# A change to a kernel

A Trainium2 kernel in Tile. Each change is traced through the code before it is run; then its result is given, and at the end why.

## The inputs

From the reference program:

~~~python
D_MODEL = 1024
BATCH = 1
SEQ = 512
DEPTH = 1
GRID_W = 64
HEAD_DIM = 64
NA_HEADS = 8
NA_KH_MAX = 8
NA_KW = 16
NA_QBLK = 16
NA_BAND = 2 * NA_KW
NA_W = NA_HEADS * HEAD_DIM
GQA_HEADS = 8
GQA_KV_HEADS = 2
GQA_QBLK = 128
ROPE_THETA = 10000.0
GQA_Q_W = GQA_HEADS * HEAD_DIM
GQA_KV_W = GQA_KV_HEADS * HEAD_DIM
MEM_TOKENS = 256
MEM_HEADS = 4
MEM_HEAD_DIM = 128
MEM_W = MEM_HEADS * MEM_HEAD_DIM
N_BRANCH = 3
BRANCH_WIDTH = 512
GATE_W = N_BRANCH * D_MODEL
IN_W = 3 * NA_W + GQA_Q_W + 2 * GQA_KV_W + MEM_W + GATE_W
N_EXPERTS = 16
EC_CAPACITY_FACTOR = 2
D_FF_EXPERT = 1024
LN_EPS = 1e-5
RMS_EPS = 1e-6
DN_ALPHA = (2 * DEPTH) ** 0.25
DN_BETA = (8 * DEPTH) ** -0.25
NEG_INF = -1e30
kernel_name = "hybrid_natten_gqa_mem_ec_moe_deepnorm"
_drawn_inputs = setup_inputs
def setup_inputs(seed: int = 0) -> dict:
    key = jax.random.key(seed)
    ks = jax.random.split(key, 20)
    def nrm(k, shape, scale):
        return jax.random.normal(k, shape, jnp.float32) * scale
    return {
        "x": nrm(ks[0], (BATCH, SEQ, D_MODEL), 1.0),
        "mem": nrm(ks[1], (BATCH, MEM_TOKENS, D_MODEL), 1.0),
        "w_in": nrm(ks[2], (DEPTH, D_MODEL, IN_W), D_MODEL ** -0.5),
        "b_gate": nrm(ks[3], (DEPTH, GATE_W), 0.1),
        "na_rpb": nrm(ks[4], (DEPTH, NA_HEADS, 2 * NA_KH_MAX - 1, 2 * NA_KW - 1), 0.05),
        "gqa_q_gain": 1.0 + nrm(ks[5], (DEPTH, HEAD_DIM), 0.1),
        "gqa_k_gain": 1.0 + nrm(ks[6], (DEPTH, HEAD_DIM), 0.1),
        "w_mem_kv": nrm(ks[7], (DEPTH, D_MODEL, 2 * MEM_W), D_MODEL ** -0.5),
        "w_branch": nrm(ks[8], (DEPTH, N_BRANCH, BRANCH_WIDTH, D_MODEL), BRANCH_WIDTH ** -0.5),
        "w_out": nrm(ks[9], (DEPTH, D_MODEL, D_MODEL), D_MODEL ** -0.5 * DN_BETA),
        "ln1_g": 1.0 + nrm(ks[10], (DEPTH, D_MODEL), 0.1),
        "ln1_b": nrm(ks[11], (DEPTH, D_MODEL), 0.02),
        "w_router": nrm(ks[12], (DEPTH, D_MODEL, N_EXPERTS), D_MODEL ** -0.5),
        "w_gate_up": nrm(ks[13], (DEPTH, N_EXPERTS, D_MODEL, 2 * D_FF_EXPERT), D_MODEL ** -0.5),
        "w_down": nrm(ks[14], (DEPTH, N_EXPERTS, D_FF_EXPERT, D_MODEL), D_FF_EXPERT ** -0.5 * DN_BETA),
        "ln2_g": 1.0 + nrm(ks[15], (DEPTH, D_MODEL), 0.1),
        "ln2_b": nrm(ks[16], (DEPTH, D_MODEL), 0.02),
    }
def setup_inputs(seed=0):
    import zlib
    import numpy as np
    out = dict(_drawn_inputs(seed))
    spreads = {}
    factors = {'b_gate': 8.0,
     'na_rpb': 26.693,
     'gqa_q_gain': 8.0,
     'gqa_k_gain': 8.0,
     'ln1_b': 2.799,
     'ln2_b': 2.869}
    for name, (base, spread) in spreads.items():
        noise = np.random.default_rng([zlib.crc32(name.encode()), seed]).standard_normal(out[name].shape)
        drawn = base * np.exp(spread * noise) if base else spread * noise
        out[name] = __import__('jax').numpy.asarray(drawn.astype(out[name].dtype))
    for name, factor in factors.items():
        out[name] = (out[name] * factor).astype(out[name].dtype)
    return out
~~~

## The kernel

This version passes the check below. Parts that the changes do not touch are left out, as marked.

~~~python
import math
from contextlib import ExitStack
import concourse.bass as bass
import concourse.tile as tile
from concourse import mybir
from concourse.masks import make_identity
from concourse._compat import with_exitstack
F32 = mybir.dt.float32
F32R = mybir.dt.float32r
F16 = mybir.dt.float16
I32 = mybir.dt.int32
AF = mybir.ActivationFunctionType
# ... lines 13 to 15 left out
P = 128
D = 1024
S = 512
KD = 8
NT = 4
NEXP = 16
CAP = 64
# ... lines 23 to 33 left out
STAY = ("Ma", "Mb", "hi", "t", "tmp", "oh", "lo", "G1a", "G1b")
# ... lines 35 to 38 left out
LAST_ROWS = "bf"
# ... lines 40 to 47 left out
def expert_order():
    order = []
    for e in range(NEXP):
# ... lines 51 to 54 left out
        order += [("gu", e, k) for k in range(lead, KD)]
# ... lines 56 to 82 left out
def layer_kernel(ctx: ExitStack, tc: tile.TileContext, xt, xn, first0, wu, bgate, rpb, gains, wrt,
# ... lines 84 to 89 left out
    cp = ctx.enter_context(tc.tile_pool(name="cp", bufs=1))
# ... lines 91 to 93 left out
    mp = mixers.enter_context(tc.tile_pool(name="mp", bufs=1, reuse_waits="tile"))
    ps = ctx.enter_context(tc.tile_pool(name="ps", bufs=1, space=PSUM))
    ctx.enter_context(tc.manual_schedule())
    def R(tag, shape, name, dt=F32, bufs=None):
        return pools.get(tag, rp if tag in STAY else mp).tile(shape, dt, name=name, tag=tag, bufs=bufs)
# ... lines 99 to 101 left out
    PS_BUFS = {"mm": 3, "S0": 1, "S1": 1, "T0": 1, "T1": 1, "Y": 1}
# ... lines 103 to 113 left out
    def RH(tag, name, dt=F32R):
        return Halves(*(R(tag + c, [P, 4, S], name + c, dt) for c in "ab"))
    turn = {"S": 0, "T": 0}
    def PB(tag, name, shape=(P, 512), ix=None):
        if tag in turn:
            if ix is None:
                ix = turn[tag]
                turn[tag] = 1 - ix
            tag += str(ix)
        return ps.tile(list(shape), F32, name=name, tag=tag, bufs=PS_BUFS[tag])
    def small(shape, name, dt=F32, bufs=2):
        return sp.tile(shape, dt, name=name, tag=name, bufs=bufs)
    def hi_lo(hi, lo, src):
        nc.scalar.copy(hi, src)
        nc.vector.tensor_tensor(lo, src, hi.bitcast(F32), op=ALU.subtract)
# ... lines 129 to 144 left out
    def hi_tile(i):
        return R(("hi", "hiB", "hi3")[i % 3], [P, 1024], f"whi{i}", F32R)
    class Stream:
# ... lines 148 to 167 left out
        def _split(self):
# ... lines 169 to 172 left out
            if i in HOMES:
                both = R(HOMES[i], [P, 2, 1024], f"whl{i}", F32R)
                hi, lo = both[:, 0], both[:, 1]
            else:
                hi = hi_tile(i)
                lo = lo_tile(i)
            hi_lo(hi, lo, raw)
            self.hl[i] = (hi, lo)
# ... lines 181 to 196 left out
    after = {}
    ws = Stream()
    fr = [R(t, [P, 2, 768], f"first{j}") for j, t in enumerate(("A2", "Ma"))]
    fh = [R(t, [P, 2, 768], f"firsth{j}", F32R) for j, t in enumerate(("A3", "E0"))]
    fl = [R(t, [P, 2, 768], f"firstl{j}", F32R) for j, t in enumerate(("A4", "Mb"))]
# ... lines 202 to 212 left out
    xr = [R("A0", [P, 4, S], "xr0"), R("A1", [P, 4, S], "xr1")]
# ... lines 214 to 246 left out
    table = cp.tile([P, CAP + 48], F32, name="iota_t")
    iota_t, minus_half = table[:, :CAP], table[:, CAP:CAP + NT]
    nc.gpsimd.memset(minus_half, -0.5)
    nc.sync.dma_start(iota_t, iota)
    lnT = cp.tile([P, 5, KD], F32, name="lnT")
    nc.sync.dma_start(lnT[:, :2], lnt)
    gT = cp.tile([P, KD], F32, name="gT")
    nc.gpsimd.tensor_scalar(gT, lnT[:, 0], 1.0 / X_SCALE, None, op0=ALU.mult)
    def t_piece(acc, whi, wlo, rh, rl, nk):
        for k in range(nk):
            w_h, w_l = whi(k), wlo(k)
            nc.tensor.matmul(acc, w_h, rh[:, k], start=(k == 0), stop=False)
            nc.tensor.matmul(acc, w_h, rl[:, k], start=False, stop=False)
            nc.tensor.matmul(acc, w_l, rh[:, k], start=False, stop=(k == nk - 1))
    def t_unit(acc, u, rh, rl):
        h = u[0].rearrange("p (k c) -> p k c", k=KD)
        lo = u[1].rearrange("p (k c) -> p k c", k=KD)
        t_piece(acc, lambda k: h[:, k], lambda k: lo[:, k], rh, rl, KD)
    def n_chunk(acc, us, ah, al, m, hooks={}):
        c = slice(m * P, (m + 1) * P)
        for k in range(KD):
# ... lines 268 to 272 left out
            nc.tensor.matmul(acc, al[:, k, c], h, start=False, stop=(k == KD - 1))
    def first_unit(acc):
        for i in range(4):
            ks = (2 * i, 2 * i + 1)
            for k in ks:
                nc.tensor.matmul(acc, first_part(fh, k, 512, P), memh[:, k], start=(k == 0), stop=False)
            for k in ks:
                nc.tensor.matmul(acc, first_part(fh, k, 512, P), meml[:, k], start=False, stop=False)
                nc.tensor.matmul(acc, first_part(fl, k, 512, P), memh[:, k], start=False, stop=(k == KD - 1))
# ... lines 282 to 285 left out
    def g_mem():
# ... lines 287 to 290 left out
        qm = [R(t, [P, 4, S], f"qmT{t}", F32R) for t in ("A2", "Ma")]
        ST.update(mkT=mk, mv=mv, qmT=qm)
        def k_item(h):
            u, = ws.take()
            ws.prefetch()
            acc = PB("mm", f"mk{h}")
# ... lines 297 to 304 left out
        def q_item(h):
            u, = ws.take()
            ws.prefetch()
            acc = PB("mm", f"qm{h}")
            t_unit(acc, u, xh, xl)
            yield
            nc.scalar.activation(qm[0][:, h], acc, AF.Copy, scale=1.0 / math.sqrt(128.0))
            nc.vector.scalar_tensor_tensor(qm[1][:, h], acc, 1.0 / math.sqrt(128.0), qm[0][:, h].bitcast(F32),
                                           op0=ALU.mult, op1=ALU.subtract)
        def v_item(q):
            us = ws.take(2)
            for m in range(2):
                acc = PB("mm", f"mv{q}{m}")
# ... lines 318 to 332 left out
    def rope_stages(q, zs, nh, which):
# ... lines 334 to 347 left out
        def s3():
            nc.vector.tensor_tensor(z, z, rs[:, :, None].to_broadcast([P, n, 64]), op=ALU.mult)
            nc.vector.tensor_tensor(z, z, gain_t[:, which, None, :].to_broadcast([P, n, 64]), op=ALU.mult)
        def s4(part):
# ... lines 352 to 355 left out
            cb = csn_t[:, :, 0, None, :].to_broadcast([P, NT, nh, 32])
            sb = csn_t[:, :, 1, None, :].to_broadcast([P, NT, nh, 32])
            if part == 0:
# ... lines 359 to 361 left out
            else:
                for i, op in enumerate((ALU.subtract, ALU.add)):
                    nc.vector.tensor_tensor(d2[:, :, :, :, i], t2[:, :, :, :, i], u2[:, :, :, :, i], op=op)
        s4a, s4b = (lambda: s4(0)), (lambda: s4(1))
        def heads_T(pair):
            tp = PB("mm", f"rT{q}{pair}", (P, NT, P))
# ... lines 368 to 394 left out
    def g_gqa():
        kk = R("A7", [P, 4, S], "kk", F32R)
        b1t = R("B1", [P, 2, 1024], "vgt")
        vg = b1t[:, 0, :512].rearrange("p (m f) -> p m f", m=NT)
        ST.update(khh=kk[:, 0:2], klo=kk[:, 2:4], vg=vg, qs=(R("A4", [P, 4, S], "qs0", F32R), R("A8", [P, 4, S], "qs1", F32R)),
                  rope=(R("VS", [P, 1024], "ropesq"), b1t[:, 1]), zr=R("B0", [P, 2, 1024], "ropeout"))
        for q in range(3):
            us = ws.take(2)
            zs = ST["A5" if q % 2 else "A6"][:, 1, :512 if q == 0 else 1024].rearrange("p (m c) -> p m c", m=NT)
            for m in range(NT):
                acc = PB("mm", f"gq{q}{m}")
# ... lines 406 to 414 left out
    def g_na_v():
        v = R("B0", [P, NT, S], "v_na")
        ST["v_na"] = v
        us = ws.take(4)
        for m in range(NT):
            acc = PB("mm", f"nv{m}")
            c = slice(m * P, (m + 1) * P)
            for k in range(KD):
# ... lines 423 to 425 left out
                nc.tensor.matmul(acc, xl[:, k, c], h, start=False, stop=(k == KD - 1))
# ... lines 427 to 431 left out
        vs = R("VS", [P, 3, S], "v_shift")
# ... lines 433 to 435 left out
    def gate_piece(g, j, dst):
        u, = ws.take()
        ws.prefetch()
        acc = PB("mm", f"gate{g}{j}")
        t_unit(acc, u, xh, xl)
        return lambda: nc.scalar.activation(dst, acc, AF.Tanh, bias=bg_t[:, g * 8 + j:g * 8 + j + 1], scale=0.5)
    def proj_piece(u, jj, yh, yl, nm):
        acc = PB("mm", nm)
# ... lines 444 to 447 left out
    def g_branch(g, first, pre=None):
        if first:
            ST["macc"] = RH("M", "macc", F32)
        macc = ST["macc"]
        for jp in range(4):
            th = []
            for jj in range(2):
                t = hm[:, :S] if jj else R("t", [P, S], f"th{g}{jp}{jj}")
# ... lines 456 to 461 left out
            for jj in range(2):
# ... lines 463 to 465 left out
                if first:
                    nc.vector.scalar_tensor_tensor(macc[:, j], th[jj], 1.0, acc, op0=ALU.add, op1=ALU.mult)
                else:
                    tmp = R("tmp", [P, S], f"tm{g}{j}", bufs=2)
# ... lines 470 to 473 left out
    def g_na_qk(hp):
        if hp == 0:
            ST["nqk"] = R("A0", [P, 4, S], "nqk", F32R)
            ST["nklo"] = R("A1", [P, 2, S], "nklo", F32R)
        st, klo = ST["nqk"], ST["nklo"]
        for i in range(2):
            u, = ws.take()
            ws.prefetch()
            acc = PB("mm", f"nqk{hp}{i}")
            t_unit(acc, u, xh, xl)
            yield
            for h in range(2):
# ... lines 486 to 488 left out
                if i == 0:
                    q = st[:, h]
                    nc.scalar.activation(q[hb:hb + 64], src, AF.Copy, scale=0.125)
# ... lines 492 to 499 left out
    def g_na_gates():
        sg = [R("A4", [P, 4, S], "sg0"), R("A7", [P, 4, S], "sg1")]
# ... lines 502 to 511 left out
    class MemUnit:
# ... lines 513 to 515 left out
        def S(self):
            self.s = PB("S", f"ms{self.hp}{self.m}", (P, 2, 256))
# ... lines 518 to 524 left out
        def soft(self):
# ... lines 526 to 529 left out
            for h in range(2):
                nc.scalar.activation(self.p[:, h], self.s[:, h], AF.Exp, bias=nm[:, h:h + 1],
# ... lines 532 to 552 left out
    class GqaUnit:
# ... lines 554 to 556 left out
        def S(self):
            self.s = []
            for h in range(2):
# ... lines 560 to 562 left out
                s = PB("S", f"gs{self.hp}{self.m}{h}")
# ... lines 564 to 566 left out
        def soft(self):
# ... lines 568 to 570 left out
            for h in range(2):
                nc.vector.tensor_reduce(nm[:, h:h + 1], self.s[h], axis=AX.X, op=ALU.max, negate=True)
                nc.scalar.activation(self.p[:, h], self.s[h], AF.Exp, bias=nm[:, h:h + 1],
# ... lines 574 to 587 left out
        def PV(self, group):
            self.y = PB("Y", f"gy{self.hp}{self.m}")
            kvh = self.hp // 2
            for j, u in enumerate(group):
# ... lines 592 to 601 left out
    def na_bias(hp):
# ... lines 603 to 610 left out
        for ty in range(3):
            for h in range(2):
                nc.gpsimd.tensor_tensor(
                    bm[:, h, ty].rearrange("p (b r c) -> p r b c", b=4, r=8),
                    bf[:, h, :, 16 - 8 * ty:48 - 8 * ty].rearrange("p r (b c) -> p r b c", b=4),
                    mask_t[:, ty, None, :].to_broadcast([P, 8, 32]).rearrange("p r (b c) -> p r b c", b=4),
                    op=ALU.add)
        ST[f"bm{hp}"] = bm
    class NaUnit:
# ... lines 620 to 624 left out
        def S(self):
            self.s = [PB("S", f"ns{self.id}{h}", (P, 2, 256)) for h in range(2)]
# ... lines 627 to 634 left out
        def soft(self):
# ... lines 636 to 639 left out
            for h in range(2):
                nc.vector.tensor_tensor(self.p[:, h], self.s[h], bm[:, h, self.cp2:self.cp2 + 2], op=ALU.add)
                nc.vector.tensor_reduce(nm[:, h], self.p[:, h], axis=AX.X, op=ALU.max, negate=True)
                for i in range(2):
                    nc.scalar.activation(self.p[:, h, i], self.p[:, h, i], AF.Exp, bias=nm[:, h, i:i + 1],
# ... lines 645 to 682 left out
    class Attn:
        def __init__(self):
            self.units = []
            self.last = None
# ... lines 687 to 689 left out
        def step(self):
            u = self.units.pop(0) if self.units else None
            a, b = self.last, self.ready
# ... lines 693 to 696 left out
            if u:
                u.S()
# ... lines 699 to 715 left out
            self.last = u
# ... lines 717 to 730 left out
    class Ring:
# ... lines 732 to 743 left out
        def group(self, groups, limit):
            self.limit = limit
            self.pairs = {t: (f"W{PAIRS.index(g[:2])}", 2048 * len(g), 2048 * j) for g in groups for j, t in enumerate(g)}
# ... lines 747 to 760 left out
        def load(self):
# ... lines 762 to 768 left out
            if parted:
                t = [R(g, [P, D], f"{name}_{j}") for j, g in enumerate(PAIRED[tags[0]])]
# ... lines 771 to 778 left out
            for j, tag in enumerate(tags):
# ... lines 780 to 799 left out
    ST["y2"] = (R("A0", [P, 4, S], "ymh", F32R), R("A1", [P, 4, S], "yml", F32R))
    at.add([MemUnit(hp, m) for hp in range(2) for m in range(NT)])
# ... lines 802 to 804 left out
    ST["y1"] = (R("A2", [P, 4, S], "ygh", F32R), R("A3", [P, 4, S], "ygl", F32R))
    at.add([GqaUnit(hp, m) for hp in range(4) for m in range(NT)])
# ... lines 807 to 811 left out
    at.add([NaUnit(0, i) for i in range(2)])
    dump("vg", ST["vg"]); dump("v_na", ST["v_na"])
    dump("ygh", ST["y1"][0].bitcast(F32))
    ST["y0"] = (R("A5", [P, 4, S], "ynh", F32R), R("A6", [P, 4, S], "ynl", F32R))
# ... lines 816 to 824 left out
    aff, pos = (cp.tile([P, NT, NEXP], F32, name=n) for n in ("aff", "pos"))
# ... lines 826 to 848 left out
    def router_scale():
        nc.vector.tensor_reduce(fold, ident.rearrange("p (j e) -> p e j", e=32)[:, :NEXP], axis=AX.X, op=ALU.add)
        for i, w in enumerate((wg_t, wb_t)):
            nc.vector.tensor_tensor(w, wr_t, lnT[:, i, :, None].to_broadcast([P, KD, NEXP]), op=ALU.mult)
            nc.vector.tensor_reduce(wsum[:, i], w.rearrange("p k e -> p e k"), axis=AX.X, op=ALU.add)
    def router_sums():
        wps.append(PB("mm", "wps")[:, :2 * NEXP])
        nc.tensor.matmul(wps[0], ones_f, wsum.rearrange("p a e -> p (a e)"), start=True, stop=True)
    def router_centre():
        nc.vector.tensor_copy(rb, wps[0][:, NEXP:])
        nc.vector.scalar_tensor_tensor(wg_g[:, :, :NEXP], wps[0][:, None, :NEXP].to_broadcast([P, KD, NEXP]), -1.0 / D, wg_t,
# ... lines 860 to 865 left out
    mhl = [R(t, [P, 2, KD, P], f"mhl{m}", F32R) for m, t in enumerate(("G0a", "G0b", "G1a", "G1b"))]
    macc = ST["macc"]
    def g_na_proj():
        for jp in range(4):
            u, = ws.take()
            ws.prefetch()
            for jj in range(2):
# ... lines 873 to 875 left out
                tmp = R("tmp", [P, S], f"tm0{j}", bufs=2)
# ... lines 877 to 882 left out
    tri_t = R("oh", [P, 3, P], "tri_t", F16)
# ... lines 884 to 890 left out
    for i, f in enumerate((lambda: load_x1(0), lambda: load_x1(1), lambda: ring.more(8), lambda: ring.more(9),
# ... lines 892 to 910 left out
    lgT.update({(m, 4): rt[:, r:r + 2].rearrange("p a b -> p (a b)") for m, r in enumerate((0, 2, 12))})
    def r_groups(m, k0):
        gp = PB("mm", f"lgt{m}{k0}")[:, :P]
# ... lines 914 to 916 left out
    def r_fold(m):
        LG[m] = PB("mm", f"lg{m}")
        for k0 in (0, 4):
            nc.tensor.matmul(LG[m][:, :NEXP], lgT[m, k0], fold, start=(k0 == 0), stop=(k0 == 4))
    def r_rest(m, k0, n):
        if k0 == 4:
            LG[m] = PB("mm", f"lg{m}")
# ... lines 924 to 930 left out
    def row_scale(ms, nq):
        c = slice(ms[0], ms[-1] + 1)
        for m in ms:
# ... lines 934 to 938 left out
    def affinity(ms):
        ex = {m: LG[m][:, NEXP:2 * NEXP] for m in ms}
        for m in ms:
            nc.vector.scalar_tensor_tensor(lgA[:, m], LG.pop(m)[:, :NEXP], rs_y[:, m:m + 1], rb, op0=ALU.mult,
                                           op1=ALU.add)
        c = slice(ms[0], ms[-1] + 1)
        nc.vector.tensor_reduce(nmx[:, c], lgA[:, c], axis=AX.X, op=ALU.max, negate=True)
        for m in ms:
            nc.scalar.activation(ex[m], lgA[:, m], AF.Exp, bias=nmx[:, m:m + 1], accum_out=sme[:, m:m + 1])
        yield
        nc.vector.reciprocal(rce[:, c], sme[:, c])
        for m in ms:
            nc.vector.scalar_tensor_tensor(aff[:, m], ex[m], rce[:, m:m + 1], ones_f[:, :NEXP], op0=ALU.mult, op1=ALU.mult)
        yield
    def r_back(m):
# ... lines 954 to 956 left out
        ap = PB("T" if m == 2 else "mm", f"ap{m}")
# ... lines 958 to 960 left out
    def norm_cols(ms):
        c = slice(ms[0], ms[-1] + 1)
        nc.gpsimd.tensor_scalar(r13[:, c], rs_y[:, c], X_SCALE, None, op0=ALU.mult)
        for m in ms:
            nc.gpsimd.tensor_scalar(nb_t[:, m:m + 1], mvs[:, m, 0:1], r13[:, m:m + 1], -1.0, op0=ALU.mult, op1=ALU.mult)
    def parts(mp):
        t = X1[mp].bitcast(F16)
        return t[:, :, :D], t[:, :, D:]
    def part(i, m):
        return parts(m // 2)[i][:, m % 2]
    normed = {}
    COLS = [slice(h * 512, h * 512 + 512) for h in range(2)]
    def x1_norm(m):
        scaled = dict(bias=nb_t[:, m:m + 1], scale=r13[:, m:m + 1])
        if m == NT - 1:
            normed[m] = n = [R("tmp", [P, 512], f"xn{m}{h}", bufs=2) for h in range(2)]
            for t, c in zip(n, COLS):
                nc.scalar.activation(t, x1(m)[:, c], AF.Identity, **scaled)
            for t, c in zip(n, COLS):
                nc.scalar.copy(part(0, m)[:, c], t)
        else:
            whole = R("hm" if m < 2 else "hiB", [P, D], f"xn{m}")
            normed[m] = [whole[:, c] for c in COLS]
            nc.scalar.activation(whole, x1(m), AF.Identity, **scaled)
            nc.scalar.copy(part(0, m), whole)
    def x1_low(m):
        for t, c in zip(normed.pop(m), COLS):
            nc.gpsimd.tensor_tensor(part(1, m)[:, c], t, part(0, m)[:, c], op=ALU.subtract)
    def wo_part(acc, m, u, kp, c, n, hooks={}):
        h, lo = (x.rearrange("p (k c) -> p k c", k=2) for x in u)
        for k in range(2):
            kk = 2 * kp + k
            hooks.get(kk, lambda: None)()
            nc.tensor.matmul(acc, mhl[m][:, 0, kk], h[:, k, c:c + n], start=(kk == 0), stop=False)
            nc.tensor.matmul(acc, mhl[m][:, 0, kk], lo[:, k, c:c + n], start=False, stop=False)
            nc.tensor.matmul(acc, mhl[m][:, 1, kk], h[:, k, c:c + n], start=False, stop=(kk == KD - 1))
    accs = [PB(("mm", "mm", "mm", "Y")[m], f"wo{m}") for m in range(NT)]
    for kp in range(4):
        u, = ws.take()
        ws.prefetch(2)
        for m in range(NT):
            wo_part(accs[m], m, u, kp, 0, 512)
            if kp == 3:
                wo_evac(m, accs[m], 0, 512, 0)
                if m == 3:
                    r_groups(0, 0)
                    r_groups(1, 0)
                if m:
                    r_transpose(m - 1, 0)
    us = ws.take(2)
    ws.prefetch(2)
    us += ws.take(2)
    ring.upto(N_EARLY + 6)
    def w_rest(m, c, n, q, hooks={}):
        acc = PB("S", f"woc{m}{c}")
        for kp in range(4):
            wo_part(acc[:, :n], m, us[kp], kp, c, n, hooks)
        wo_evac(m, acc, 512 + c, n, q)
    def rounds(src, lead, dst, back):
        for r in range(8):
            win = src[:, lead - 8 * (r + 1) if lead else 0:]
            b = 56 - 8 * r if back else 8 * r
            t = fresh[:, b:b + 8] if back and r == 0 else dst[:, b:b + 8]
            old = fresh[:, 56:] if lead and r == 0 else win
            nc.vector.max(out=t, in_=old)
            yield
            if r < 7:
                nc.vector.match_replace(out=win, in_to_replace=t, in_values=old, imm_value=-1.0)
                yield
    def steps(*gens):
        for g in gens:
            next(g, None)
    def all_of(g):
        for _ in g:
            pass
    def keep_warm(n, bank="T"):
        warm2 = PB(bank, "warm2")
        for _ in range(n):
            nc.tensor.matmul(warm2[:, :P], ident, ident, start=True, stop=True)
    w_rest(0, 0, 512, 1, {2: lambda: r_transpose(3, 0), 5: then(lambda: r_groups(2, 0), lambda: r_groups(3, 0))})
    w_rest(1, 0, 512, 1, {2: lambda: r_transpose(0, 4)})
    all_of(row_scale((0, 1), 2))
    norm_cols((0, 1))
    fresh = PB("Y", "fresh")[:48, :192]
    nc.scalar.copy(fresh, a23)
    w_rest(2, 0, 512, 1, {1: lambda: r_transpose(1, 4), 3: then(lambda: r_groups(0, 4), lambda: r_groups(1, 4)),
                          4: then(lambda: r_fold(0), lambda: r_fold(1), lambda: all_of(affinity((0, 1))), lambda: x1_norm(0), lambda: x1_low(0)),
                          7: then(lambda: r_back(0), lambda: r_back(1))})
    seg = rounds(a01, 0, a23[:, 0:64], True)
    all_of(row_scale((2,), 2))
    norm_cols((2,))
    steps(*[seg] * 6)
    w_rest(3, 0, 256, 1, {2: lambda: r_transpose(2, 4), 6: then(lambda: r_groups(2, 4), lambda: x1_norm(1))})
    f2 = affinity((2,))
    def third():
        r_fold(2)
        steps(f2, seg, seg, f2, seg, seg, seg)
    w_rest(3, 256, 256, 2, {1: third, 4: lambda: r_transpose(3, 4, 2)})
    r_rest(3, 4, 2)
    r_transpose(3, 6, 2)
    r_back(2)
    r_rest(3, 6, 2)
    keep_warm(5)
    all_of(row_scale((3,), 3))
    steps(seg)
    f3 = affinity((3,))
    steps(f3, seg, f3)
    r_back(3)
    all_of(seg)
    norm_cols((3,))
    rl = R("t", [P, 6, NT * NEXP], "rl")
    msk = rl[:, 0].bitcast(F16).rearrange("p (m a e) -> p m a e", m=NT, a=2)
# ... lines 1073 to 1078 stand in the diff
        x1_low(m)
    aff3 = cp.tile([P, NT, NEXP, 3], F16, name="aff3")
    def split_aff():
        both = rl[:, 4:6].rearrange("p a (m e) -> p a m e", m=NT)
        a, b = both[:, 0], both[:, 1]
        nc.gpsimd.tensor_scalar(a, aff, A_SCALE, None, op0=ALU.mult)
        nc.scalar.copy(aff3[:, :, :, 0], a)
        nc.gpsimd.tensor_tensor(b, a, aff3[:, :, :, 0], op=ALU.subtract)
        nc.scalar.copy(aff3[:, :, :, 1], b)
        nc.gpsimd.tensor_tensor(aff3[:, :, :, 2], b, aff3[:, :, :, 1], op=ALU.subtract)
    keep_warm(29)
    mixers.close()
    singles = ExitStack()
    mp = singles.enter_context(tc.tile_pool(name="np", bufs=1, reuse_waits="tile"))
    for t in PLACES:
        R(t, [P, 2048], f"next{t}")
    ring.whole = True
    ring.upto(len(RING))
    dump("aff", aff)
    all_of(rounds(a23, 64, top, False))
    rev = PB("S", "rev")[:NEXP, :64]
    nc.scalar.copy(rev, top[32:48, ::-1])
    nc.vector.scalar_tensor_tensor(rev, rev, 1.0, top[:NEXP], op0=ALU.mult, op1=ALU.max)
    cut = small([NEXP, 1], "cut", bufs=1)
# ... lines 1103 to 1123 stand in the diff
        nc.vector.tensor_tensor(pos[:, :, e], cnt[:, :, 0, e], cnt[:, :, 1, e], op=ALU.add)
    positions(slice(0, 2))
    split_aff()
    id16 = cp.tile([P, P], F16, name="id16")
    nc.scalar.copy(id16, ident)
    dump("pos", pos)
    OH, XS, GW = {}, {}, {}
    E = NEXP - 1
    late = small([P, 64], "rp16", bufs=1)
    late_used = [0]
    def late_small(n, dt=F32):
        at_ = late_used[0]
        late_used[0] += n
        assert late_used[0] <= 64
        t = late[:, at_:at_ + n]
        return t if dt == F32 else t.bitcast(dt)
    def onehot(pr):
        if pr == E // 2:
            last = R(LAST_ROWS, [P, 2, KD, P], "xslast")
            XS[pr] = last[:, 0]
            OH[pr] = oh = last[:, 1, :NT // 2].rearrange("p a b -> p (a b)").bitcast(F16).rearrange("p (m s) -> p m s", m=NT)
        else:
            OH[pr] = oh = R("oh", [P, NT, P], f"oh{pr}", F16)
        for m in range(NT):
            nc.vector.tensor_tensor(oh[:, m].rearrange("p (e s) -> p e s", e=2),
# ... lines 1149 to 1154 stand in the diff
            XS[pr] = R("hi", [P, KD, P], f"xs{pr}")
        xs = XS[pr]
        g = PB({3: "S", 4: "T"}.get(f, "mm"), f"ga{pr}{f}", ix=int(pr == 0))[:, :P]
        for m in range(NT):
            for i in range(2):
                for r in SIDES if pr == 0 else (slice(0, P),):
                    nc.tensor.matmul(g[r], part(i, m)[:, f * P + r.start:f * P + r.stop], oh[:, m],
                                     start=(i == 0 and m == 0), stop=(i == 1 and m == NT - 1))
        if f % 2:
            nc.scalar.activation(xs[:, f], g, AF.Identity, bias=lnT[:, 1, f:f + 1], scale=gT[:, f:f + 1])
        else:
            nc.vector.tensor_scalar(xs[:, f], g, gT[:, f:f + 1], lnT[:, 1, f:f + 1], op0=ALU.mult, op1=ALU.add)
    def gather_gates(pr):
        oh = OH[pr]
        GW[pr] = gw = small([P, 2], "gw", bufs=2)
        gp = PB("Y", f"gw{pr}")[:, :6]
        for m in range(NT):
            for r in SIDES if pr == 0 else (slice(0, P),):
                nc.tensor.matmul(gp[r], oh[:, m, r], aff3[:, m, 2 * pr:2 * pr + 2].rearrange("p e a -> p (e a)"),
                                 start=(m == 0), stop=(m == NT - 1))
        for j in range(2):
            for b in (0, 64):
                nc.vector.tensor_reduce(gw[b:b + 64, j:j + 1], gp[j * 64:j * 64 + 64, 3 * j:3 * j + 3], axis=AX.X, op=ALU.add)
        nc.vector.tensor_scalar(gw, gw, 0.5 / A_SCALE, None, op0=ALU.mult)
    def gather(pr):
        for f in range(KD):
# ... lines 1181 to 1187 stand in the diff
        def half(k, w, b):
            xs = XS[pr][:, k, i * CAP:(i + 1) * CAP]
            for hf in range(2):
                nc.tensor.matmul(GU[e][b][hf * 64:hf * 64 + 64], xs, w[b][:, hf * 512:hf * 512 + 512],
                                 start=(k == 0), stop=(k == KD - 1))
        if e == NEXP - 1 and len(ks) > 1:
            ws_ = [ring.get("gu", e, k) for k in ks]
            for b in range(2):
                for k, w in zip(ks, ws_):
                    half(k, w, b)
            for k in ks:
                ring.done("gu", e, k)
# ... lines 1200 to 1206 stand in the diff
        g, u = GU.pop(e)
        HT[e] = th = R("t", [P, 512], f"h{e}")
        nc.scalar.activation(th, g, AF.Tanh, scale=0.5)
        nc.vector.scalar_tensor_tensor(th, th, 1.0, g, op0=ALU.add, op1=ALU.mult)
        for c in (slice(0, 256), slice(256, 512)) if e == NEXP - 1 else (slice(0, 512),):
            nc.vector.scalar_tensor_tensor(th[:, c], th[:, c], GW[e // 2][:, e % 2:e % 2 + 1], u[:, c], op0=ALU.mult,
                                           op1=ALU.mult)
    def h_transpose(e):
        h = HT[e]
        tp = PB("mm", f"ht{e}", (P, 4, P))
        for c in range(4):
            nc.tensor.transpose(tp[:, c], h[:, c * P:(c + 1) * P], ident)
        t = R("tmp", [P, 4, P], f"hT{e}", bufs=2)
        HT[e] = t
        nc.vector.tensor_copy(t, tp)
    def half_transpose(h, t, i):
        tp = PB("mm", f"htl{i}", (P, 4, P))
        for c in range(2 * i, 2 * i + 2):
            nc.tensor.transpose(tp[:, c], h[:, c * P:(c + 1) * P], ident)
        nc.scalar.copy(t[:, 2 * i:2 * i + 2], tp[:, 2 * i:2 * i + 2])
    def products(e, ys, first, hooks={}):
        hT = HT.pop(e)
        for k in range(4):
            w = ring.get("dn", e, k)
            for j in range(2):
                hooks.get((k, j), lambda: None)()
                hf, c = divmod(2 * k + j, 4)
                for o in range(2):
                    nc.tensor.matmul(ys[o][o * 64:o * 64 + 64], hT[:, c, hf * 64:hf * 64 + 64],
                                     w[j][:, o * 512:(o + 1) * 512],
                                     start=(first and k == 0 and j == 0), stop=(k == 3 and j == 1))
            ring.done("dn", e, k)
    def down(e, hooks={}):
        y = PB("Y", f"y{e}")
        products(e, (y, y), True, hooks)
        pr, ep = divmod(e, 2)
        if ep == 0:
            both = R("lo", [P, 2, D], f"y{pr}", F32R)
            YP[pr] = (both[:, 0], both[:, 1])
        yh, yl = YP[pr]
        r = slice(ep * 64, ep * 64 + 64)
        for o in range(2):
            c = slice(o * 512, (o + 1) * 512)
            hi_lo(yh[r, c], yl[r, c], y[o * 64:o * 64 + 64])
    GT = {}
    def slots_T(pr, other):
        gp = PB("S", f"gT{pr}", (P, NT, P), ix=other)
        for m in range(NT):
            nc.tensor.matmul(gp[:, m], OH[pr][:, m], id16, start=True, stop=True)
        g = R("tmp", [P, NT, P], f"GT{pr}", F32R, bufs=2)
        GT[pr] = g
        nc.scalar.copy(g, gp)
    ACC = {}
    def acc_of(m):
        if m // 2 not in ACC:
            ACC[m // 2] = R("G1a" if m < 2 else "G1b", [P, 2, D], f"acc{m // 2}")
        return ACC[m // 2][:, m % 2]
    def ln_row(row, h, nm, bank="mm", ix=None):
        bc = PB(bank, nm, ix=ix)
        for j in range(4):
            r = 8 * row + 4 * h + j
            nc.tensor.matmul(bc[:, j * P:(j + 1) * P], id32[:, r:r + 1].to_broadcast([64, P]), lnhl, start=True, stop=True)
        return bc
    class Residual:
        def __init__(self):
            self.row = {}
        def rows(self, i, banks=(("mm", None), ("mm", None))):
            for h, (bank, ix) in enumerate(banks):
                self.row[i, h] = ln_row(i, h, f"r1{i}{h}", bank, ix)[:, None, :].to_broadcast([P, 2, 512])
        def part(self, mp, h):
            acc_of(2 * mp)
            return ACC[mp][:, :, h * 512:(h + 1) * 512]
        def add(self, h):
            c = slice(h * 512, (h + 1) * 512)
            for mp in range(2):
                hi, lo = parts(mp)
                nc.vector.tensor_tensor(self.part(mp, h), hi[:, :, c], lo[:, :, c], op=ALU.add)
        def scale(self, h):
            for mp in range(2):
                a = self.part(mp, h)
                nc.vector.scalar_tensor_tensor(a, a, DN_ALPHA / X_SCALE, self.row[0, h], op0=ALU.mult, op1=ALU.mult)
        def shift(self, h):
            for mp in range(2):
                a = self.part(mp, h)
                nc.vector.scalar_tensor_tensor(a, self.row[1, h], DN_ALPHA, a, op0=ALU.mult, op1=ALU.add)
        def finish(self):
            self.rows(0, (("S", 1), ("T", 1)))
            self.rows(1)
            for f in (self.scale, self.shift):
                f(0)
                f(1)
    def combine(pr, other, banks={3: "S", 4: "T"}):
        yh, yl = YP.pop(pr)
        g = GT.pop(pr)
        for i in range(2 * NT):
            m, o = divmod(i, 2)
            c = slice(o * 512, (o + 1) * 512)
            tag = banks.get(i, "mm")
# ... lines 1305 to 1310 left out
    def table_rows(i):
        if i == 0:
            row, tab = (R(t, [P, 2, D], f"last{t}") for t in ("Ma", "Mb"))
# ... lines 1314 to 1322 left out
    def last_tables():
# ... lines 1324 to 1330 left out
        nc.vector.scalar_tensor_tensor(junk, ST["pair"][:, :64], 1.0, iota_t, op0=ALU.mult, op1=ALU.mult, accum_out=low)
# ... lines 1332 to 1339 left out
    def last_own():
        own, half, base = OH[E // 2][:, :, CAP:], ST["half"], ST["base"]
        nc.vector.tensor_copy(ST["pick"], own)
        code = late_small(2, F16)
# ... lines 1344 to 1346 left out
        at = PB("S", "rowat", ix=1)
# ... lines 1348 to 1352 left out
    class Rows:
        def __init__(self):
            self.sums, self.sq = (late_small(2 * NT).rearrange("p (o m) -> p o m", o=2) for _ in range(2))
            self.nm, self.v, self.y = (late_small(NT) for _ in range(3))
        def slots(self):
            gp = PB("T", "gTe", (P, NT, P), ix=0)
            own = OH[E // 2][:, :, :CAP]
            for m in range(NT):
                for r, _ in HALVES:
                    nc.tensor.matmul(gp[r, m], own[:, m], id16, start=True, stop=True)
            nc.scalar.copy(self.g, gp)
        def match(self):
            oh, prev = OH[E // 2], OH[E // 2 - 1]
            self.mp = mp = PB("mm", "same")[:, :2 * CAP]
            for m in range(NT):
                nc.tensor.matmul(mp[:, CAP:], prev[:, m], oh[:, m, CAP:], start=(m == 0), stop=False)
        def match_own(self):
            oh, mp = OH[E // 2], self.mp
            own = R(OWN_ROWS, [P, 2 * D], "GTe", F32R)
            self.g = own[:, :NT * P].rearrange("p (m s) -> p m s", m=NT)
            self.same, self.same6 = (own[:, NT * P + i * 3 * CAP:NT * P + (i + 1) * 3 * CAP] for i in range(2))
            for r, _ in HALVES:
                for m in range(NT):
                    nc.tensor.matmul(mp[r, :CAP], oh[:, m, :CAP], oh[:, m, CAP:], start=False, stop=(m == NT - 1))
            self.spread_match(self.same, mp[:, :CAP])
            self.spread_match(self.same6, mp[:, CAP:])
        def spread_match(self, t, mp):
            nc.scalar.copy(t[:, CAP:2 * CAP], mp)
            for i in (0, 2):
                nc.gpsimd.tensor_scalar(t[:, i * CAP:(i + 1) * CAP], iota_t, 0.0, None, op0=ALU.mult)
        def add_match(self, t, ys):
            for y in ys:
                for o, (_, c) in enumerate(HALVES):
                    nc.tensor.matmul(ST["fin"], t[:, (1 - o) * CAP:(3 - o) * CAP], y[:, c], start=False, stop=False)
        def down(self):
            ys = PB("Y", f"y{E - 1}a"), PB("T", f"y{E - 1}b", ix=0)
            self.yy = R("lo", [P, 2, D], "ye", F32R)[:, 0]
            products(E - 1, ys, True)
            for (r, c), y in zip(HALVES, ys):
                hi_lo(self.yy[0:64, c], self.yy[64:128, c], y[r])
        def combine(self, m):
            for o, (_, c) in enumerate(HALVES):
                cb = PB("T" if m % 2 and o else "mm", f"cbe{m}{o}", ix=0)
                nc.tensor.matmul(cb, self.g[:, m], self.yy[:, c], start=True, stop=True)
                a = acc_of(m)[:, c]
                nc.vector.scalar_tensor_tensor(a, a, 1.0, cb, op0=ALU.mult, op1=ALU.add, accum_out=self.sums[:, o, m:m + 1])
            nm = self.nm[:, m:m + 1]
            nc.vector.tensor_scalar(nm, self.sums[:, 0, m:m + 1], self.sums[:, 1, m:m + 1], -1.0 / D, op0=ALU.add, op1=ALU.mult)
            for o, (_, c) in enumerate(HALVES):
                nc.scalar.activation(ST["junk"], acc_of(m)[:, c], AF.Square, bias=nm, accum_out=self.sq[:, o, m:m + 1])
        def take(self, m):
            for r, c in HALVES:
                nc.tensor.matmul(ST["fin"][r], ST["pick"][:, m], acc_of(m)[:, c], start=(m == 0), stop=False)
        def centre(self, m):
            x = acc_of(m)
            nc.vector.scalar_tensor_tensor(x, x, self.nm[:, m:m + 1], ST["g2"], op0=ALU.add, op1=ALU.mult)
        def spread(self):
            nc.vector.tensor_tensor(self.v, self.sq[:, 0], self.sq[:, 1], op=ALU.add)
            nc.vector.tensor_scalar(self.v, self.v, 1.0 / D, LN_EPS, op0=ALU.mult, op1=ALU.add)
            rsqrt_pool(self.y, self.v)
        def finish(self, m):
            x = acc_of(m)
            nc.vector.scalar_tensor_tensor(x, x, self.y[:, m:m + 1], ST["b2"], op0=ALU.mult, op1=ALU.add)
            nc.sync.dma_start(out[:, m], x)
    def last_rows(h, hT):
        fin = ST["fin"]
        t, d = PB("T", "lastst", ix=0)[:, :2], PB("Y", "lastd")[:, :1]
        nc.tensor.matmul(t, ST["pair"], ST["eps2"], start=True, stop=False)
        products(E, (fin, fin), False, {(0, 1): lambda: half_transpose(h, hT, 1)})
        st, mv = late_small(6), late_small(2)
        v, y = (late_small(1) for _ in range(2))
        x = R("t", [P, 512], "lastx")
        nc.vector.bn_stats(st, fin)
        nc.vector.bn_aggr(mv, st)
        nc.tensor.matmul(d, ST["diff"], mv[:, 0:1], start=True, stop=True)
        nc.tensor.matmul(t, ST["pair"], mv, start=False, stop=True)
        nc.vector.tensor_scalar(v, d, d, t[:, 1:2], op0=ALU.mult, op1=ALU.add)
        rsqrt_pool(y, v)
        nc.vector.scalar_tensor_tensor(x, fin, t[:, 0:1], ST["gB"], op0=ALU.subtract, op1=ALU.mult)
        nc.vector.scalar_tensor_tensor(x, x, y, ST["bB"], op0=ALU.mult, op1=ALU.add)
# ... lines 1433 to 1453 stand in the diff
                if k == 3:
                    h_transpose(e - 1)
                    if odd:
                        if e > 1:
                            combine((e - 3) // 2, 1 - odd)
                        slots_T(e // 2, 1 - odd)
                    if e == 12:
                        table_rows(1)
                        steps(own)
                    if e == 13:
                        rows.match()
                        rows.match_own()
                        rows.slots()
                gate_up(e, (k,))
                if e == 2 and 0 < k < 3:
                    res.add(k - 1)
                if e == 12 and k == 0:
                    last_tables()
                    own = last_own()
                    steps(own)
            if odd and e < NEXP - 3:
                onehot(e // 2 + 1)
            if e == NEXP - 5:
                ends.close()
                lp = ctx.enter_context(tc.tile_pool(name="lq", bufs=1, reuse_waits="tile"))
                pools.update({OWN_ROWS: lp, LAST_ROWS: lp})
                for t in (OWN_ROWS, LAST_ROWS):
                    R(t, [P, 2048], f"home{t}")
                onehot(E // 2)
            down(e - 1, {(2, 0): res.finish} if e == 2 else {})
            if e == 4:
                wide.close()
                mp = ctx.enter_context(tc.tile_pool(name="qp", bufs=1, reuse_waits="tile"))
                ring.group(QUADS, len(ring.order))
            for k in range(4, KD):
                if (e, k) == (2, 6):
                    singles.close()
                    wide = ExitStack()
                    mp = wide.enter_context(tc.tile_pool(name="wp", bufs=1, reuse_waits="tile"))
                    ring.group(PAIRS, N_PAIR)
                gate_up(e, (k,))
        elif e == NEXP - 2:
            gate_up(e, (0,))
            ST["fin"] = PB("S", "fin", ix=1)
            rows.take(0)
            gate_up(e, (1,))
            h_transpose(e - 1)
            rows.take(1)
            gate_up(e, (2,))
            down(e - 1)
            rows.take(2)
            gate_up(e, (3,))
            rows.take(3)
            gate_up(e, (4,))
            ys = YP[e // 2 - 1]
            combine(e // 2 - 1, 1, {3: "Y", 4: "T"})
            gate_up(e, (5, 6, 7))
        else:
            gate_up(e, (0,))
            h_transpose(e - 1)
            rows.add_match(rows.same6, ys)
            rows.down()
            gate_up(e, (1,))
            for m in (0, 2):
                rows.combine(m)
                rows.combine(m + 1)
                gate_up(e, (m + 2,))
                rows.centre(m)
                gate_up(e, (m + 3,))
                rows.centre(m + 1)
            gate_up(e, (6, 7))
        act_h(e)
        if e % 2 and e < NEXP - 3:
            gather(e // 2 + 1)
            if e == NEXP - 5:
                gather(E // 2)
                table_rows(0)
    rows.add_match(rows.same, (rows.yy,))
    keep_warm(1, "mm")
    h_last, HT[E] = HT[E], R("tmp", [P, 4, P], f"hT{E}", bufs=2)
    hT_last = HT[E]
    half_transpose(h_last, hT_last, 0)
    keep_warm(1, "mm")
# ... lines 1537 to 1644 left out
~~~

## The check

Each version is built for the chip and then run in the instruction-level simulator with its race detector on. The run must end, and the outputs must be finite and agree with the reference within bounds. A version can fail by a data race, a semaphore race, a deadlock, NaN or inf, wrong values, a read of memory that it has not written, or a refusal by the build. The simulator fills memory that was never written with NaN and refuses most reads of bytes that still belong to an earlier tile. Tile gives a tile its slot at its first write; tiles of one tag take their slots in the order in which the code first writes them, while other ready work may be reordered; a deadlock over slots is found when the kernel is built.

## Change 1, to the kernel above

~~~diff
--- before.py
+++ after.py
@@ -1073,6 +1073,8 @@
     ones_h = rl[:, 1].bitcast(F16)
     cnt = rl[:, 2:4].rearrange("p a (m e) -> p m a e", m=NT)
     nc.gpsimd.memset(ones_h, 1.0)
+    zero_h = rl[:, 2].bitcast(F16)
+    nc.gpsimd.memset(zero_h, 0.0)
     x1_low(1)
     for m in (2, 3):
         x1_norm(m)
@@ -1103,21 +1105,21 @@
     nc.vector.tensor_reduce(cut, rev, axis=AX.X, op=ALU.min)
     thp = PB("S", "thp")
     nc.tensor.matmul(thp[:, :NEXP], cut.to_broadcast([NEXP, P]), ident[:NEXP, :NEXP], start=True, stop=True)
+    cnp = PB("S", "cnp", (P, NT, 2, NEXP))
+    nc.tensor.matmul(cnp.rearrange("p m a e -> p (m a e)"), ones_h, zero_h, start=True, stop=False)
     keep_warm(2)
     thb = thp[:, None, :NEXP].to_broadcast([P, NT, NEXP])
     nc.vector.tensor_tensor(msk[:, :, 0], aff, thb, op=ALU.is_gt)
     nc.vector.tensor_tensor(msk[:, :, 1], aff, thb, op=ALU.is_equal)
-    cnp = PB("S", "cnp", (P, NT, 2, NEXP))
-    def count(a, b, block, first=False):
+    for k in range(NT):
+        nc.tensor.matmul(cnp[:, :, 1], ones_h, msk[:, k, 0][:, None, :].to_broadcast([P, NT, NEXP]), start=False, stop=False)
+    def count(a, b, block, last=False):
         nc.tensor.matmul(a.rearrange("p m a e -> p (m a e)"), tri_t[:, block], b.rearrange("p m a e -> p (m a e)"),
-                         start=first, stop=False)
-    count(cnp, msk, 0, True)
+                         start=False, stop=last)
     for d in range(1, NT):
         count(cnp[:, d:], msk[:, :NT - d], 1)
         count(cnp[:, :NT - d], msk[:, d:], 2)
-    for k in range(NT):
-        nc.tensor.matmul(cnp[:, :, 1], ones_h, msk[:, k, 0][:, None, :].to_broadcast([P, NT, NEXP]), start=False,
-                         stop=(k == NT - 1))
+    count(cnp, msk, 0, True)
     keep_warm(3)
     def positions(e):
         nc.vector.tensor_tensor(cnt[:, :, :, e], cnp[:, :, :, e], msk[:, :, :, e], op=ALU.mult)
@@ -1149,6 +1151,17 @@
                                     iota_t[:, None, :CAP].to_broadcast([P, 2, CAP]),
                                     pos[:, m, 2 * pr:2 * pr + 2, None].to_broadcast([P, 2, CAP]), op=ALU.is_equal)
     SIDES = (slice(0, 64), slice(64, 128))
+    def first_onehot(i, ms):
+        for m in ms:
+            nc.vector.tensor_tensor(OH[0][:, m, SIDES[i]], iota_t, pos[:, m, i:i + 1].to_broadcast([P, CAP]), op=ALU.is_equal)
+    def first_gather(i):
+        g = PB("mm", f"ga00{i}")[:, :CAP]
+        for m in range(NT):
+            for a in range(2):
+                for r in SIDES:
+                    nc.tensor.matmul(g[r], part(a, m)[:, r], OH[0][:, m, SIDES[i]], start=(a == 0 and m == 0),
+                                     stop=(a == 1 and m == NT - 1))
+        return g
     def gather_block(pr, f):
         oh = OH[pr]
         if pr not in XS:
@@ -1181,7 +1194,7 @@
             gather_block(pr, f)
         gather_gates(pr)
     GU, HT, YP = {}, {}, {}
-    def gate_up(e, ks):
+    def gate_up(e, ks, hook=lambda: None):
         pr, i = divmod(e, 2)
         if ks[0] == 0:
             GU[e] = tuple(PB(t, f"{n}{e}", ix=0 if e == NEXP - 1 and t == "S" else e % 2) for t, n in (("S", "g"), ("T", "u")))
@@ -1200,7 +1213,9 @@
             return
         for k in ks:
             w = ring.get("gu", e, k)
-            for b in (1, 0) if (e, k) == (NEXP - 1, 0) else (0, 1):
+            for n, b in enumerate((1, 0) if (e, k) == (NEXP - 1, 0) else (0, 1)):
+                if n:
+                    hook()
                 half(k, w, b)
             ring.done("gu", e, k)
     def act_h(e):
@@ -1433,21 +1448,27 @@
         nc.gpsimd.indirect_dma_start(out.rearrange("p m (h n) -> (p m h) n", h=2),
                                      bass.IndirectOffsetOnAxis(ap=ST["rowat"], axis=0), x, None,
                                      bounds_check=2 * S - 1, oob_is_err=False)
-    onehot(0)
-    gather_block(0, 0)
+    OH[0] = R("oh", [P, NT, P], "oh0", F16)
+    XS[0] = R("hi", [P, KD, P], "xs0")
+    first_onehot(0, range(NT))
+    g = first_gather(0)
+    first_onehot(1, (0, 1))
+    nc.vector.tensor_scalar(XS[0][:, 0, :CAP], g, gT[:, 0:1], lnT[:, 1, 0:1], op0=ALU.mult, op1=ALU.add)
+    first_onehot(1, (2, 3))
     positions(slice(2, NEXP))
-    gather_block(0, 1)
     own = iter(())
     res = Residual()
     rows = Rows()
     for e in range(NEXP):
         if e == 0:
             for k in range(KD):
-                gate_up(0, (k,))
+                gate_up(0, (k,), (lambda: gather_block(0, 1)) if k == 0 else lambda: None)
                 if k < KD - 2:
                     gather_block(0, k + 2)
                 elif k == KD - 2:
                     gather_gates(0)
+                    g = first_gather(1)
+                    nc.scalar.activation(XS[0][:, 0, CAP:], g, AF.Identity, bias=lnT[:, 1, 0:1], scale=gT[:, 0:1])
         elif e < NEXP - 2:
             odd = e % 2
             for k in range(4):
~~~

### Trace

1. Hunks in order.
 - Hunk 1: `zero_h`, a F16 view of `rl[:, 2]` (tag "t"), is memset to 0.0 on gpsimd.
 - Hunk 2: `cnp` (PSUM tag S) moves above `keep_warm(2)` and is opened by `ones_h` × `zero_h`. The four `ones_h` matmuls come next, then the off-diagonal counts, and the diagonal count closes the group.
 - Hunk 3: new `first_onehot` (half a one-hot, DVE) and `first_gather` (tag "mm", 64 columns).
 - Hunks 4 and 5: `gate_up` gets a `hook`, run between b=0 and b=1.
 - Hunk 6: the prologue builds `OH[0]` and `XS[0]` by hand. Block f=0 is filled in two halves, and `gather_block(0, 1)` moves into the hook.

2. Bytes of `zero_h`. `rl` is [P, 6, 64] F32, so `rl[:, 2]` is 64 words, or 128 F16, as wide as `cnp` (4·2·16 = 128). `msk` is `rl[:, 0]`, `ones_h` is `rl[:, 1]`, and `split_aff` uses `rl[:, 4:6]`. The overlap is with `cnt = rl[:, 2:4]`. Does anything write `cnt` before the matmul reads `zero_h`? The only printed writer is `positions`, which reads `cnp` and comes after every count matmul. The write after read is on one tile, and Tile also orders the `cnp` read behind those matmuls. The memset precedes the matmul in code, so the bytes are finite zeros.

3. Slot of `cnp`. `PB("S")` alternates. `rev`, `thp` and `cnp` are consecutive S requests, and `keep_warm(2)` toggles only T, so moving `cnp` above it leaves the sequence alone. With `rev` in Sx, `thp` is in the other slot and `cnp` is in Sx. `thp` must stay live for the two `thb` compares, and it sits in the other bank. `rev` is last read by `nc.vector.tensor_reduce(cut, rev, ...)`. The `thp` matmul needs `cut`, so the release of `rev` hangs on nothing later than `cnp`'s first write. There is no cycle.

4. Accumulation in `cnp`. The opener has M = 128 and N = 128 with `start=True`. By the Trainium skill's PSUM page it clears the bits over the bank for all four quadrants, overwrites with 0, and sets the bits of its 128 columns. Every later matmul has `start=False` and so adds.
 - Ones, k=0..3: output `cnp[:, :, 1]`, 4×16, from `msk[:, k, 0]` broadcast over NT.
 - d=1: `cnp[:, 1:]` takes `msk[:, :3]` with block 1, and `cnp[:, :3]` takes `msk[:, 1:]` with block 2. d=3: one row each.
 - Last: `count(cnp, msk, 0, True)`, all 128 columns, stop.
 The terms are those of the old code. They are 0/1 products summed in fp32, so order does not change the integers. Could a matmul between them clear bits? `keep_warm` writes T, another bank.

5. `msk` readiness. The `ones_h` matmuls read a=0 only, and the a=1 compare may still be running. Those are disjoint 32-byte blocks, and both compares precede the matmuls in code, so Tile supplies the wait for the bytes that are read. The counts read both halves, also after both compares.

6. The first half one-hot. `OH[0] = R("oh", [P, NT, P], "oh0", F16)` takes the tag that `tri_t` held. Is `tri_t` still to be read? Its uses are the counts, all issued above, and `positions(slice(2, NEXP))` uses only `cnp`, `msk`, `cnt` and `pos`. The slot frees before `first_onehot(0, ...)` writes. That writes `OH[0][:, m, 0:64]` from `iota_t` [P, 64] and `pos[:, m, 0:1]` broadcast to [P, 64], both starting at partition 0. `pos` columns 0 and 1 come from `positions(slice(0, 2))`, issued earlier. Expert 0 goes to slots 0..63 and expert 1 to 64..127, as `"p (e s)"` laid them.

7. `first_gather(0)`. For m=0, a=0 it runs r = 0:64 and then r = 64:128, each `start=True`. Does the second start wipe the first? The zero region is bank × written quadrants: the first covers quadrants 0 and 1, the second 2 and 3. They are separate, so each half accumulates eight products (m=0..3, a=0..1) and stops at m=3, a=1. The stationary operand is `part(a, m)[:, r]`, features 0..127 for f=0, 64 at a time. The moving operand is 64 F16 columns already written by step 6. All 128 rows of `g` are written before DVE reads them.

8. DVE order: half 0 (four ops), half 1 for m=0,1, the `tensor_scalar` into `XS[0][:, 0, :CAP]`, half 1 for m=2,3, then the remaining positions. The `tensor_scalar` waits for PE. PE's `first_gather(0)` needs only half 0, issued ahead on DVE, so no loop forms. Half 1 writes columns 64..127 while PE reads 0..63: disjoint bytes. The operands are legal: one PSUM input, [P, 1] scalars `gT` and `lnT`, SBUF output.

9. Loop e=0, k=0. `gate_up` opens `GU[0]` in S0 and T0. `half(0, w, 0)` reads `XS[0][:, 0, 0:64]`, written in step 8. Then comes the hook, `gather_block(0, 1)`: 0 is already in `XS`, so no second tile is made. It reads all 128 columns of `OH[0]`, both halves being issued, and writes an "mm" bank, so the open S0 group is untouched. Then b=1 opens T0. Is S0 or T0 held by something unissued? If `cnp` sits in S0, its last reader `positions(slice(2, NEXP))` is already on DVE. T0 holds at most a warm-up tile with no reader.

10. Middle trip k=1: `half` reads `xs[:, 1]`, written by the hook's activation, and then `gather_block(0, 3)` takes S1. k=2: f=4 takes T1. At k=5, f=7. All blocks 1..7 are filled before their k, and the default hook is empty.

11. k=6: `gather_gates(0)` uses Y. Then `first_gather(1)` takes "mm" and reads `OH[0][:, m, 64:128]`, and ScalarE writes `XS[0][:, 0, CAP:]`. Does anything read those bytes earlier? Expert 0 has i=0 and reads 0:64 only. Expert 1 reads 64:128 from `gate_up(1, (0,))`, after this. Both halves of f=0 are therefore written once, with the same affine. `oh` is not replaced until `onehot(1)` at e=1, and `xs1` comes after e=1's matmuls.

12. "mm" has three slots. The sequence is ga000, f=1, 2, 5, 6, 7, ga001, then `ht0`. Each is evacuated by an instruction issued straight after its matmuls, except ga000, whose `tensor_scalar` follows two independent DVE ops. No slot request precedes the reader it waits on.

13. Last trip of the changed `gate_up`: for e=15, k=0, b runs (1, 0) with an empty hook, so the order is as before. The branch for several ks ignores the hook, and none is passed there.

14. `rl` life: tag "t" is next first written by `act_h(0)`, after `positions(slice(2, NEXP))` and `split_aff`. Nothing reads it later in the printed lines.

15. Weighing. No fault was met. The riskiest new access is expert 1's read of `XS[0][:, 0, CAP:]`, closed by the activation at `k == KD - 2`. Next is `zero_h` sharing bytes with `cnt`, closed by `positions` coming after the counts. The forecast is a pass. The remaining doubt lies in lines left out.

Verdict before the run: it passes the check (chance of passing: 90 in 100).

### Result

The version passed the check.

## Why change 1 passed

A near version read memory that it had not written, or went out of bounds:

~~~text
RuntimeError: Attempt to read data for sbuf tensor xs0_4641 (id: 340) accessed memory that's potentially conflicting with
  - whi72_4184 (line 98, id: 307)
~~~

From that version to this one:

~~~diff
--- before.py
+++ after.py
@@ -1214,6 +1214,6 @@
         for k in ks:
             w = ring.get("gu", e, k)
-            for i, b in enumerate((1, 0) if (e, k) == (NEXP - 1, 0) else (0, 1)):
-                if i:
+            for n, b in enumerate((1, 0) if (e, k) == (NEXP - 1, 0) else (0, 1)):
+                if n:
                     hook()
                 half(k, w, b)
~~~

The easiest break is the index in `half`. That nested function forms `XS[pr][:, k, i * CAP:(i + 1) * CAP]` from `gate_up`'s local `i`, set by `pr, i = divmod(e, 2)`, and a Python closure reads that variable when it is called. The new loop must not rebind it; `for n, b in enumerate(...)` with `if n:` does not.

The near version wrote `for i, b in enumerate(...)`. At e = 0, k = 0 the second pass (b = 1) then has i = 1 and reads columns 64 to 127 of `XS[0][:, 0]`. Those are first written at `k == KD - 2`, by the ScalarE activation after `first_gather(1)`. `xs0` has tag "hi"; 72 % 3 = 0 puts `whi72` under the same tag, so the bytes still belonged to it. This is the pair in the message.

In the passing version expert 0 keeps i = 0 for both b, reads columns 0 to 63, filled by the `tensor_scalar` before the loop, and expert 1 reads the late half only from its own `gate_up(1, (0,))`. The old loop, `for b in`, had no index to shadow. The rule comes from the code, and the refusal from the message.

The trace in hindsight. Step 11 decided it: "Expert 0 has i=0 and reads 0:64 only" is true, and its order of the late write before expert 1's read is the one that matters. Step 9 relied on the same index for b=0. Neither asked whether the new `enumerate` rebinds the `i` that `half` captures, which is the place the near version broke, so step 15 named the late half as a risk for expert 1's read, but not for expert 0's, nor the line that protects it. Recounted and right: 128 F16 in `zero_h`, eight products per half in step 7, the seven "mm" requests before `ht0` in step 12. Step 14 is limited to printed lines, and step 15 leaves doubt in those left out; the pass settles both for the simulator. The chip is not run.

To carry over. When a change adds a loop variable to a function that holds a nested function, check that its name is not one the nested function reads. This matters most where part of the indexed tile is now written late.
